# Hybrid transformer layers: sparse attention, convolution, gated linear attention, feed-forward blocks

A Trainium2 kernel in raw Bass, and a series of changes to it. Each change is traced through the code, then its result is given.

The sync queue streams weight panels into two `raw` slots, ScalarE and VectorE split each into a high and a low part, and TensorE forms each panel product as three matmuls per block into four PSUM banks that `bank_free` recycles. Attention runs as 16 units: two branches `b`, four heads `r` and two groups `g`. For each unit TensorE writes scores to banks `3 * g` to `3 * g + 2`, VectorE adds the bias and takes the maximum, ScalarE exponentiates in `s_sb`, and TensorE transposes the result through `ps[6]` and `ps[7]`. ScalarE and VectorE copy the transposes into `pt`, and TensorE multiplies them with `v_tm` into `ps[7]`. Hand-counted semaphores order all of this: `pt_ready` rises by three per unit, `pt_a` by two starting from 1, and `pt_v`, `pv_ready` and `pv_out` by one.

## The inputs

The reference program's inputs, by name, type and shape:

~~~text
x: float32 [1, 512, 1024]
mix_norm: float32 [2, 1024]
ffn_norm: float32 [2, 1024]
nsa_w_in: float32 [1, 1024, 1816]
cmp_pos_k: float32 [1, 32, 64]
cmp_pos_v: float32 [1, 32, 64]
cmp_k_w1: float32 [1, 2048, 128]
cmp_k_w2: float32 [1, 128, 64]
cmp_v_w1: float32 [1, 2048, 128]
cmp_v_w2: float32 [1, 128, 64]
pool_w: float32 [1, 4, 128, 128]
pool_scale: float32 [1, 512]
mix_w_out: float32 [1, 1024, 1024]
conv_w_pw1: float32 [1, 1024, 2048]
conv_b_pw1: float32 [1, 2048]
conv_w_dw: float32 [1, 31, 1024]
conv_b_dw: float32 [1, 1024]
conv_ln_g: float32 [1, 1024]
conv_ln_b: float32 [1, 1024]
conv_w_pw2: float32 [1, 1024, 1024]
conv_b_pw2: float32 [1, 1024]
ffn_w_gate: float32 [2, 1024, 2816]
ffn_w_up: float32 [2, 1024, 2816]
ffn_w_down: float32 [2, 2816, 1024]
final_norm: float32 [1024]
p_2: float32 [1, 1, 512, 256]
ln1_g_2: float32 [1, 1024]
w_in_2: float32 [1, 1024, 3088]
w_gate_up_2: float32 [1, 16, 256]
b_gate_2: float32 [1, 256]
conv_w_2: float32 [1, 3, 512]
gn_g_2: float32 [1, 128]
w_out_2: float32 [1, 1024, 1024]
ln2_g_2: float32 [1, 1024]
w_gate_upffn_2: float32 [1, 1024, 5632]
w_down_2: float32 [1, 2816, 1024]
ln3_g_2: float32 [1, 1024]
w_ple_gate_2: float32 [1, 1024, 1024]
w_ple_proj_2: float32 [1, 256, 1024]
lnf_g_2: float32 [1024]
~~~

## The kernel

This version passes the check below. Parts that the changes do not touch are left out, as marked.

~~~python
from contextlib import ExitStack
import concourse.bass as bass
from concourse import mybir
F32 = mybir.dt.float32
F32R = mybir.dt.float32r
ALU = mybir.AluOpType
ACT = mybir.ActivationFunctionType
AXX = mybir.AxisListType.X
P = 128
S = 512
TB = S // P
D = 1024
KD = D // P
SLOT = 2048
NH, GR, HPG, DH = 8, 2, 4, 64
NCMP = 31
NCP = 32
FH = 2816
KF = FH // P
KHALF = KF // 2
IN1 = 1816
CONV = 31
CPAD = CONV - 1
PPAD = 16
CH = 64
NCH = S // CH
GH, GDK, GDV = 4, 64, 128
LEVELS = (32, 16, 8, 4, 2, 1)
PHASES = [
# ... lines 30 to 41 left out
NPANEL, NTILE = _n, _t
PARAMS = [("mix_norm", 16), ("ffn_norm", 16), ("final_norm", 8), ("ln1_g_2", 8), ("ln2_g_2", 8), ("ln3_g_2", 8),
          ("lnf_g_2", 8), ("pool_scale", 4), ("conv_b_pw1", 16), ("conv_b_dw", 8), ("conv_ln_g", 8),
          ("conv_ln_b", 8), ("conv_b_pw2", 8), ("b_gate_2", 2), ("gn_g_2", 1)]
COL = {}
# ... lines 47 to 54 left out
NORMS = [COL["mix_norm"], COL["ffn_norm"], COL["mix_norm"] + 8, COL["ffn_norm"] + 8, COL["final_norm"],
# ... lines 56 to 58 left out
OFF = {3: 0, 2: 512, 0: 896, 1: 1024}
class Chain:
    def __init__(self, eng, sem):
        self.eng, self.sem, self.base, self.j = eng, sem, 0, 0
    def link(self, ins):
        ins.then_inc(self.sem, 1)
        self.j += 1
        self.eng.wait_ge(self.sem, self.base + self.j)
    def loop(self, i, per):
        self.before = self.base + self.j
        self.base, self.j, self.per = i * per + self.before, 0, per
    def done(self, count):
        assert self.j == self.per, self.j
        self.base, self.j = self.before + count * self.per, 0
def program(nc, t):
    ctx = ExitStack()
    with ctx:
        def sb(name, shape, dt=F32):
            return ctx.enter_context(nc.sbuf_tensor(name, shape, dt))
        sems = {}
        def sem(name):
            if name not in sems:
                sems[name] = ctx.enter_context(nc.semaphore(name))
            return sems[name]
# ... lines 83 to 100 left out
        def region(parts):
            got = []
            with ExitStack() as r:
                for name, shape, dt in parts:
                    got.append(r.enter_context(nc.sbuf_tensor(name, shape, dt)))
            return got
# ... lines 107 to 142 left out
        ps = [ctx.enter_context(nc.psum_tensor(f"ps{i}", [P, S], F32)) for i in range(8)]
# ... lines 144 to 146 left out
        def bank(tile):
            return ps[tile % 4]
        block = ctx.enter_context(nc.Block())
        @block.sync
        def _(sp):
            def load(n, slot, halves):
                if not (isinstance(n, int) and n < 2):
                    sp.wait_ge(split_done, n - 1)
                for dst, src in halves:
                    sp.dma_start(dst, src).then_inc(raw_full[slot], 16)
            def slot8(s):
                return raw[:, s].rearrange("p (k j c) -> p k j c", k=KD, j=2)
            def cols256(w, c0, s):
                v = w.rearrange("(k p) n -> p k n", p=P)
                r = raw[:, s].rearrange("p (k c) -> p k c", k=KD)
                return [(r[:, 0:4, :], v[:, 0:4, c0]), (r[:, 4:8, :], v[:, 4:8, c0])]
            def pair(w, c0, c1, s):
                v = w.rearrange("(k p) n -> p k n", p=P)
                r = slot8(s)
                return [(r[:, :, 0, :], v[:, :, c0]), (r[:, :, 1, :], v[:, :, c1])]
            def straight(name, count, halves):
                for i in range(count):
                    n = N0[name] + i
                    load(n, n % 2, halves(i, n % 2))
            def looped(name, count, halves):
                with sp.Fori(0, count // 2) as i:
                    for j in range(2):
                        n = N0[name] + j
                        load(2 * i + n, n % 2, halves(2 * i + j, n % 2))
# ... lines 176 to 183 left out
            for j, name in enumerate(("kvc", "kvs", "kvw")):
                straight(name, 1, lambda i, s: cols256(w, bass.ds(512 + 256 * j, 256), s))
            straight("gate", 1, lambda i, s: [
                (slot8(s)[:, a:a + 4, 0, 0:24], w.rearrange("(k p) n -> p k n", p=P)[:, a:a + 4, 1280:1304])
                for a in (0, 4)])
            straight("u", 2, lambda i, s: cols256(w, bass.ds(1304 + 256 * i, 256), s))
            for name in ("ck", "cv"):
                w1 = t["cmp_k_w1" if name == "ck" else "cmp_v_w1"][0].rearrange("(k p) n -> p k n", p=P)
                straight(name, 1, lambda i, s: [
                    (raw[:, s].rearrange("p (k c) -> p k c", c=P)[:, a:a + 8], w1[:, a:a + 8]) for a in (0, 8)])
            straight("pool", 1, lambda i, s: [
                (raw[:, s, 0:512].rearrange("p (g e) -> p g e", g=4)[:, a:a + 2],
                 t["pool_w"][0].rearrange("g c e -> c g e")[:, a:a + 2]) for a in (0, 2)])
            looped("mix", 4, lambda i, s: cols256(t["mix_w_out"][0], bass.ds(i * 256, 256), s))
            def ffn(up, dn, wg, wu, wd, off):
                looped(up, KF, lambda i, s: pair2(wg, bass.ds(i * 128, 128), wu, bass.ds(off + i * 128, 128), s))
                wdv = wd.rearrange("(h k p) n -> p h k n", p=P, h=2)
                r = [raw[:, s, 0:KHALF * P].rearrange("p (k c) -> p k c", k=KHALF) for s in range(2)]
                n = N0[dn]
                with sp.Fori(0, KD) as m:
                    for h in range(2):
                        s = (n + h) % 2
                        load(2 * m + n + h, s, [
                            (r[s][:, 0:6, :], wdv[:, h, 0:6, bass.ds(m * P, P)]),
                            (r[s][:, 6:KHALF, :], wdv[:, h, 6:KHALF, bass.ds(m * P, P)])])
            def pair2(wa, c0, wb, c1, s):
                r = slot8(s)
                return [(r[:, :, 0, :], wa.rearrange("(k p) n -> p k n", p=P)[:, :, c0]),
                        (r[:, :, 1, :], wb.rearrange("(k p) n -> p k n", p=P)[:, :, c1])]
            ffn("up1", "dn1", t["ffn_w_gate"][0], t["ffn_w_up"][0], t["ffn_w_down"][0], 0)
            w = t["conv_w_pw1"][0]
            looped("pw1", 8, lambda i, s: pair(w, bass.ds(i * 128, 128), bass.ds(i * 128 + D, 128), s))
            looped("pw2", 4, lambda i, s: cols256(t["conv_w_pw2"][0], bass.ds(i * 256, 256), s))
            ffn("up2", "dn2", t["ffn_w_gate"][1], t["ffn_w_up"][1], t["ffn_w_down"][1], 0)
            w2 = t["w_in_2"][0]
            straight("qk2", 2, lambda i, s: cols256(w2, bass.ds(256 * i, 256), s))
            straight("v2", 2, lambda i, s: cols256(w2, bass.ds(512 + 256 * i, 256), s))
            straight("g2", 2, lambda i, s: cols256(w2, bass.ds(1024 + 256 * i, 256), s))
            straight("glr", 1, lambda i, s: [
                (slot8(s)[:, a:a + 4, 0, 0:16], w2.rearrange("(k p) n -> p k n", p=P)[:, a:a + 4, 1536:1552])
                for a in (0, 4)])
            straight("cb2", 2, lambda i, s: cols256(w2, bass.ds(1552 + 256 * i, 256), s))
            looped("ccx", 4, lambda i, s: pair(w2, bass.ds(i * 128 + 2064, 128), bass.ds(i * 128 + 2576, 128), s))
            looped("mix2", 4, lambda i, s: cols256(t["w_out_2"][0], bass.ds(i * 256, 256), s))
            ffn("up3", "dn3", t["w_gate_upffn_2"][0], t["w_gate_upffn_2"][0], t["w_down_2"][0], FH)
            def ple(i, s):
                r = raw[:, s, 0:1280].rearrange("p (k c) -> p k c", c=P)
                return [(r[:, 0:8], t["w_ple_gate_2"][0].rearrange("(k p) n -> p k n", p=P)[:, :, bass.ds(i * P, P)]),
                        (r[:, 8:10], t["w_ple_proj_2"][0].rearrange("(k p) n -> p k n", p=P)[:, :, bass.ds(i * P, P)])]
# ... lines 233 to 238 left out
        def _(pool):
# ... lines 240 to 259 left out
                             (cvalid[:, :, :], t["cvalid"]), (dist[:, :], t["dist"]), (slopes[:, :], t["slopes"]),
                             (pinv[:, :], t["pinv"])):
                pool.dma_start(dst, src).then_inc(sem("att_consts"), 16)
            pool.wait_ge(sem("att_consts"), 16 * 7)
            pool.wait_ge(sem("att_zero"), 1)
            own = Chain(pool, sem("pool_seq"))
            def stage(u, r, g, first):
                if not first:
                    pool.wait_ge(sem("s_ready"), u - 1)
                    pool.wait_ge(sem("nmax_ready"), u - 1)
                h = slice(g * DH, (g + 1) * DH)
                own.link(pool.tensor_copy(slope_st[:, g:g + 1], slopes[:, bass.ds(r + g * HPG, 1)]))
                own.link(pool.tensor_copy(q_st[h, :], q_sb[h, bass.ds(r, 1), :]))
                pool.tensor_tensor(biast[:, g, :], dist[:, :], slope_st[:, g:g + 1].broadcast_to([P, S]), ALU.mult)\
                    .then_inc(sem("staged"), 1)
            def stage_rest(b):
                with pool.Fori(0, HPG - 1) as r:
                    own.loop(r, 2 * GR)
                    for g in range(GR):
                        stage(2 * r + (8 * b + g + 2), r + 1, g, False)
                    own.done(HPG - 1)
            pool.wait_ge(bank_free, T0["q"] + 8)
            for g in range(GR):
                stage(g, 0, g, True)
            for gi in range(4):
                pool.wait_ge(bank_free, T0["u"] + gi + 5)
                src, lo, w = up[:, gi], 0, 2 << gi
                for lev in range(gi + 1):
                    step = 1 << lev
                    lo += step
                    dst = wsum[:, lev % 2]
                    own.link(pool.tensor_tensor(dst[:, lo:], src[:, lo:], src[:, lo - step:PPAD + S - step], ALU.add))
                    src = dst
                pool.tensor_scalar(src[:, PPAD + w:], src[:, PPAD + w:], 1.0 / w, None, ALU.mult)
                own.link(pool.tensor_tensor(src[:, PPAD:PPAD + w], src[:, PPAD:PPAD + w], pinv[:, 0:w], ALU.mult))
                pool.tensor_tensor(up[:, gi, PPAD:], src[:, PPAD:], up[:, gi, PPAD:], ALU.subtract)\
                    .then_inc(sem("d_ready"), 1)
                pool.wait_ge(sem("d_ready"), gi + 1)
            stage_rest(0)
            for g in range(GR):
                stage(8 + g, 0, g, False)
            stage_rest(1)
            pool.wait_ge(bank_free, T0["qk2"] + 4)
            pool.dma_start(wgu[:, :], t["w_gate_up_2"][0]).then_inc(sem("gla_consts"), 16)
            pool.dma_start(glm[:, :, :], t["glm"]).then_inc(sem("gla_consts"), 16)
            pool.memset(scan1[:, :], 1.0).then_inc(sem("gla_set"), 1)
            pool.memset(ccx[:, :, 0:2], 0.0).then_inc(sem("gla_set"), 1)
            pool.wait_ge(sem("gla_set"), 2)
            pool.memset(scan1[:, :].rearrange("p (c t) -> p c t", t=CH)[:, :, 0:1], 0.0).then_inc(sem("gla_set"), 1)
            pool.wait_ge(panel_done, N0["ple"])
            pool.dma_start(ptok[:, :, :], t["p_2"][0, 0].rearrange("(b p) c -> p b c", p=P))\
                .then_inc(sem("p_in"), 16)
        @block.scalar
        def _(act):
            seq = Chain(act, sem("act_seq"))
            def hi(n, i=0):
                act.wait_ge(raw_full[n % 2], 32 * i + 32 * (n // 2 + 2))
                if n >= 2:
                    act.wait_ge(panel_done, 2 * i + (n - 1))
                act.activation(whi[:, n % 2], raw[:, n % 2], ACT.Copy).then_inc(hi_done, 1)
            def square(q, k, src, kk=None):
                if q or k >= 2:
                    act.wait_ge(sem("sq_added"), k + (8 * q - 1))
                act.activation(sq[:, (k if kk is None else kk) % 2], src, ACT.Square).then_inc(sem("sq_ready"), 1)
            def cast(dst, src, name, scale=1.0):
                act.activation(dst, src, ACT.Copy, scale=scale).then_inc(sem(name), 1)
            def gain(q, k):
                return par[:, bass.ds(NORMS[q] + k, 1)]
            def root(q):
                act.wait_ge(sem("sumsq"), q + 1)
                act.activation(rstd[:, :], ps[4][:, :], ACT.Sqrt, bias=(eps5 if q == LN else eps6)[:, :],
                               scale=1.0 / D).then_inc(sem("std_ready"), 1)
# ... lines 332 to 350 left out
            for j, name in enumerate(("ck", "cv")):
                act.wait_ge(sem("cmp_set"), j + 1)
                if j:
                    act.wait_ge(panel_done, N0["cv"])
                cast(cmp_hi[:, :, :], cmpf[:, :, :], "cmp_hi")
                hi(N0[name] + 1)
                act.wait_ge(bank_free, T0[name] + 5)
                act.activation(ghid[:, j], t1[:, j, 0:62], ACT.Gelu_apprx_tanh).then_inc(sem("ghid_ready"), 1)
            act.wait_ge(sem("c_shifted"), 1)
            act.activation(s_sb[:, 0, 0:1024], s_sb[:, 0, 0:1024], ACT.Exp).then_inc(sem("c_exp"), 1)
            act.wait_ge(sem("c_pv"), 2)
            act.activation(acc[:, 1], ps[1][:, :], ACT.Copy)
            act.wait_ge(sem("c_pv"), 4)
            act.activation(acc[:, 3], ps[3][:, :], ACT.Copy).then_inc(sem("pt_a"), 1)
            def exps(u, g):
                act.wait_ge(sem("nmax_ready"), u + 1)
                for qb in range(TB):
                    w = (qb + 1) * P
                    e = s_sb[:, g, OFF[qb]:OFF[qb] + w]
                    ins = act.activation(e, e, ACT.Exp, bias=nmx[:, g, qb:qb + 1], accum_out=sm[:, g, qb:qb + 1])
                ins.then_inc(sem("p_ready"), 1)
            def copy_pt(u):
                act.wait_ge(sem("pt_ready"), 3 * u + 1)
                act.wait_ge(sem("pv_ready"), u + 1)
                act.activation(pt[:, 0:512], ps[6][:, :], ACT.Copy).then_inc(sem("pt_a"), 1)
                act.wait_ge(sem("pt_ready"), 3 * u + 3)
                act.activation(pt[:, 1024:1280], ps[6][:, 0:256], ACT.Copy).then_inc(sem("pt_a"), 1)
            for b in range(2):
                for g in range(GR):
                    exps(8 * b + g, g)
                with act.Fori(0, HPG - 1) as r:
                    for g in range(GR):
                        copy_pt(2 * r + (8 * b + g))
                        exps(2 * r + (8 * b + g + 2), g)
                for g in range(GR):
                    copy_pt(8 * b + 6 + g)
            for gi in range(4):
                act.wait_ge(sem("d_ready"), gi + 1)
                cast(act_hi[:, 4 + gi], up[:, gi, PPAD:], "d_hi")
            hi(N0["pool"] + 1)
            for k in range(4):
                act.wait_ge(sem("oT_ready"), k + 1)
                cast(act_hi[:, k], ps[4 + k][:, :], "o_hi")
            for gi in range(4):
                act.wait_ge(bank_free, T0["pool"] + gi + 5)
                cast(act_hi[:, 4 + gi], t1[:, gi % 2], "y_hi")
            def late(q, name, extra=None):
                for i in range(4):
                    hi(N0[name] + i + 1)
                    for k in (2 * i, 2 * i + 1):
                        act.wait_ge(bank_free, T0[name] + k + 5)
                        square(q, k, x[:, k])
                act.wait_ge(panel_done, N0[name] + 4)
                for k in range(KD):
                    cast(act_hi[:, k], x[:, k], f"xhi{q}", gain(q, k))
            late(FFN1, "mix")
            def ffn(f, q, up_, dn, qn):
# ... lines 408 to 481 left out
            for h in range(GH):
                act.wait_ge(sem("go_sum"), h + 1)
                act.wait_ge(sem("go_rstd"), h) if h else None
                act.activation(t3[:, h % 2], ps[h][:, :], ACT.Sqrt, bias=eps6[:, :], scale=1.0 / GDV)\
                    .then_inc(sem("go_std"), 1)
# ... lines 487 to 497 left out
            def ple(i, j, more):
                if more:
                    hi(N0["ple"] + j + 1, i)
                act.wait_ge(bank_free, 4 * i + (T0["ple"] + 2 * j + 5))
                act.activation(t3[:, j], t1[:, j], ACT.Sigmoid).then_inc(sem("ple_sig"), 1)
                act.wait_ge(sem("ple_x"), 2 * i + (j + 1))
                square(OUT, 2 * i + j, x[:, bass.ds(2 * i + j, 1), :], j)
# ... lines 505 to 511 left out
        def _(pe):
            def mm3(out, lhs, rhs, start, stop):
                pe.matmul(out, lhs[0], rhs[0], start=start, stop=False)
                pe.matmul(out, lhs[0], rhs[1], start=False, stop=False)
                return pe.matmul(out, lhs[1], rhs[0], start=False, stop=stop)
            def slot(n, k, width=256, c0=0):
                a = slice(k * width + c0, k * width + c0 + P)
                return whi[:, n % 2, a], wlo[:, n % 2, a]
            def act_k(k):
                return act_hi[:, k], act_lo[:, k]
            def tile(T, i4, lhs, rhs, ks, sig, start=True, stop=True, act_wait=None):
                if start:
                    pe.wait_ge(bank_free, i4 + (T + 1))
                for k in ks:
                    if act_wait:
                        pe.wait_ge(sem(act_wait), k + 1)
                    ins = mm3(bank(T)[:, :], lhs(k), rhs(k), start and k == ks[0], stop and k == ks[-1])
                ins.then_inc(sig, 1)
            def panel2(name, j, i=0, lhs=None, act_wait=None, after=None):
                n, T = N0[name] + j, T0[name] + 2 * j
                pe.wait_ge(split_done, 2 * i + (n + 1))
                for c in range(2):
                    f = lhs(n, c) if lhs else (lambda k: slot(n, k, 256, c * P))
                    tile(T + c, 4 * i, f, act_k, range(KD), panel_done if c else tile_done,
                         act_wait=act_wait if c == 0 else None)
                    if c == 0 and after:
                        after()
            def sumsq(q):
                pe.wait_ge(sem("sq_added"), 8 * q + 8)
                pe.matmul(ps[4][:, :], ones[:, :], sqacc[:, :], start=True, stop=True).then_inc(sem("sumsq"), 1)
            pe.wait_ge(sem("ident_in"), 16)
            pe.wait_ge(sem("x_in"), 16 * TB)
# ... lines 544 to 555 left out
            for i in range(2):
                panel2("q", i, act_wait=f"act{MIX}" if i == 0 else None,
                       after=(lambda: sumsq(MIX)) if i == 0 else None)
            panel2("kvc", 0)
            for br, name in enumerate(("kvs", "kvw")):
# ... lines 561 to 566 left out
            pe.wait_ge(split_done, n + 1)
            tile(T0["gate"], 0, lambda k: slot(n, k), act_k, range(KD), panel_done)
            panel2("u", 0)
            pe.wait_ge(sem("gate_sig"), 1)
# ... lines 571 to 574 left out
            for j, name in enumerate(("ck", "cv")):
# ... lines 576 to 584 left out
                if j == 0:
                    pe.matmul(ps[4][0:DH, 0:62], w2c[:, 0], ghid[:, 0], start=True, stop=True)\
                        .then_inc(sem("kcmp_ready"), 1)
                else:
                    for g in range(GR):
                        ins = pe.matmul(ps[5][0:NCMP, g * DH:(g + 1) * DH], ghid[:, 1, g * NCMP:(g + 1) * NCMP],
                                        w2c[:, 1], start=True, stop=True)
                    ins.then_inc(sem("vcmp_ready"), 1)
            pe.wait_ge(sem("kbd_ready"), 1)
            pe.wait_ge(sem("vbd_ready"), 1)
            pe.wait_ge(bank_free, T0["pool"] + 4)
            for b in range(TB):
                for r in range(HPG):
                    out = ps[b // 2][:, (b % 2) * 256:(b % 2 + 1) * 256].rearrange("p (g r n) -> p g r n", g=GR, r=HPG)
                    ins = pe.matmul(out[:, :, r, :], q_sb[:, r, b * P:(b + 1) * P], kbd[:, :],
                                    start=True, stop=True)
            ins.then_inc(sem("c_scores"), 1)
            pe.wait_ge(sem("c_probs"), 1)
            for g in range(GR):
                for b in range(TB):
                    ins = pe.transpose(ps[6 + g][:, b * P:(b + 1) * P],
                                       s_sb[:, 0, b * 256 + g * P:b * 256 + (g + 1) * P], ident[:, :])
            ins.then_inc(sem("c_pT"), 1)
            pe.wait_ge(sem("c_pT_copied"), 1)
            for b in range(TB):
                for g in range(GR):
                    ins = pe.matmul(ps[b][:, g * 256:(g + 1) * 256], pc_t[:, g, b * P:(b + 1) * P], vbd[:, g],
                                    start=True, stop=True)
                ins.then_inc(sem("c_pv"), 1)
            def scores(u, b, g):
                pe.wait_ge(sem("staged"), u + 1)
                h = slice(g * DH, (g + 1) * DH)
                for qb, bk, c in ((3, 0, 0), (2, 1, 0), (0, 1, 384), (1, 2, 0)):
                    ins = pe.matmul(ps[3 * g + bk][:, c:c + (qb + 1) * P], q_st[h, qb * P:(qb + 1) * P],
                                    k_sb[h, b, 0:(qb + 1) * P], start=True, stop=True)
                ins.then_inc(sem("s_ready"), 1)
            def output(u, b, g):
                def pT(kb, bk, c):
                    for qb in range(kb, TB):
                        o = OFF[qb] + kb * P
                        ins = pe.transpose(ps[bk][:, c + (qb - kb) * P:c + (qb - kb + 1) * P],
                                           s_sb[:, g, o:o + P], ident[:, :])
                    return ins
                pe.wait_ge(sem("p_ready"), u + 1)
                pe.wait_ge(sem("pt_a"), 2 * u + 1)
                pT(0, 6, 0).then_inc(sem("pt_ready"), 1)
                pe.wait_ge(sem("pv_out"), u + 1)
                pT(1, 7, 0)
                pT(3, 7, 384).then_inc(sem("pt_ready"), 1)
                pe.wait_ge(sem("pt_a"), 2 * u + 2)
                pT(2, 6, 0).then_inc(sem("pt_ready"), 1)
                pe.wait_ge(sem("pt_v"), u + 1)
                pe.wait_ge(sem("pt_a"), 2 * u + 3)
                start_of = {0: 0, 1: 512, 3: 896, 2: 1024}
                for qb in range(TB):
                    for kb in range(qb + 1):
                        o = start_of[kb] + (qb - kb) * P
                        ins = pe.matmul(ps[7][:, qb * DH:(qb + 1) * DH], pt[:, o:o + P],
                                        v_tm[:, b, kb, g * DH:(g + 1) * DH], start=kb == 0, stop=kb == qb)
                ins.then_inc(sem("pv_ready"), 1)
            pe.wait_ge(sem("c_done"), 1)
            pe.wait_ge(sem("pt_a"), 1)
            for b in range(2):
                for g in range(GR):
                    scores(8 * b + g, b, g)
                with pe.Fori(0, HPG - 1) as r:
                    for g in range(GR):
                        output(2 * r + (8 * b + g), b, g)
                        scores(2 * r + (8 * b + g + 2), b, g)
                for g in range(GR):
                    output(8 * b + 6 + g, b, g)
            n = N0["pool"]
            pe.wait_ge(split_done, n + 1)
            for gi in range(4):
                pe.wait_ge(sem("d_lo"), gi + 1)
                pe.wait_ge(bank_free, T0["pool"] + gi + 1)
                ins = mm3(bank(T0["pool"] + gi)[:, :], slot(n, gi, P), act_k(4 + gi), True, True)
            ins.then_inc(panel_done, 1)
            pe.wait_ge(sem("pv_out"), 17)
            for k in range(4):
                for b in range(TB):
                    ins = pe.transpose(ps[4 + k][:, b * P:(b + 1) * P], acc[:, b, k * P:(k + 1) * P], ident[:, :])
                ins.then_inc(sem("oT_ready"), 1)
            pe.wait_ge(sem("o_lo"), 4)
            pe.wait_ge(sem("y_lo"), 4)
            with pe.Fori(0, 2) as i:
                for j in range(2):
                    panel2("mix", j, i)
            def ffn(f, q, up_, dn):
                panel2(up_, 0, act_wait=f"act{q}", after=lambda: sumsq(q))
                panel2(up_, 1)
                with pe.Fori(1, KF // 2) as i:
# ... lines 677 to 679 left out
                with pe.Fori(0, 2) as i:
                    for j in range(4):
                        for h in range(2):
                            m = n + 2 * j + h
                            pe.wait_ge(split_done, 8 * i + (m + 1))
                            pe.wait_ge(sem("hidden_lo"), KF * f + KHALF * (h + 1))
                            tile(T + j, 4 * i, lambda k: slot(m, k, P),
                                 lambda k: (hid_hi[:, h * KHALF + k], hid_lo[:, h * KHALF + k]),
                                 range(KHALF), panel_done, start=h == 0, stop=h == 1)
            ffn(0, FFN1, "up1", "dn1")
            panel2("pw1", 0, act_wait=f"act{CONVIN}", after=lambda: sumsq(CONVIN))
            panel2("pw1", 1)
            with pe.Fori(1, 4) as i:
                for j in range(2):
                    panel2("pw1", j, i)
            pe.wait_ge(sem("zsum_ready"), 1)
            pe.matmul(ps[5][:, :], ones[:, :], zsum[:, :], start=True, stop=True).then_inc(sem("zmean_ready"), 1)
            sumsq(LN)
            panel2("pw2", 0, act_wait="zlo")
# ... lines 699 to 703 left out
            sumsq(FINAL)
            panel2("qk2", 0, act_wait=f"act{GLAIN}", after=lambda: sumsq(GLAIN))
            panel2("qk2", 1)
            for name in ("v2", "g2"):
# ... lines 708 to 710 left out
            pe.wait_ge(split_done, n + 1)
            tile(T0["glr"], 0, lambda k: slot(n, k), act_k, range(KD), panel_done)
            pe.wait_ge(bank_free, T0["g2"] + 4)
            for w in range(TB):
# ... lines 715 to 721 left out
            for c in range(2):
                pe.wait_ge(sem("v2_copied"), c + 1)
                pe.matmul(ps[4 + c][:, :], wgu[:, c * P:(c + 1) * P], glr[:, :], start=True, stop=True)\
                    .then_inc(sem("logit_mm"), 1)
            with pe.Fori(0, 2) as i:
                for j in range(2):
                    panel2("ccx", j, i)
            def head(h):
                return slice((h % 2) * GDK, (h % 2 + 1) * GDK), h // 2, (h % 2) * 2 + h // 2
            pe.wait_ge(bank_free, T0["mix2"] + 4)
            for h in range(GH):
                part, c, a = head(h)
                for w in range(TB):
                    ins = pe.matmul(ps[a][:, w * P:(w + 1) * P], k2[part, c, w * P:(w + 1) * P],
                                    q2[part, c, w * P:(w + 1) * P], start=True, stop=True)
                ins.then_inc(sem("self_scores"), 1)
            for lev, m in enumerate(LEVELS):
# ... lines 739 to 779 left out
            for h in range(GH):
                pe.wait_ge(sem("osq_ready"), h + 1)
                pe.matmul(ps[h][:, :], ones[:, :], osq, start=True, stop=True).then_inc(sem("go_sum"), 1)
            pe.wait_ge(sem("go_lo"), GH)
            pe.wait_ge(sem("yc_lo"), 4)
# ... lines 785 to 788 left out
            def ple(i, j, **kw):
                n, T = N0["ple"] + j, T0["ple"] + 2 * j
                pe.wait_ge(split_done, 2 * i + (n + 1))
                tile(T, 4 * i, lambda k: slot(n, k, P), act_k, range(KD), tile_done, act_wait=kw.get("act_wait"))
                if kw.get("act_wait"):
                    sumsq(PLE)
# ... lines 795 to 820 left out
        def _(ve):
            seq = Chain(ve, sem("dve_seq"))
            def lo(n, i=0):
                ve.wait_ge(hi_done, 2 * i + (n + 1))
                ve.tensor_tensor(wlo[:, n % 2], raw[:, n % 2], whi[:, n % 2].bitcast(F32), ALU.subtract)\
                    .then_inc(split_done, 1)
            def first(name, j, i=0):
                ve.wait_ge(tile_done, 2 * i + (F0[name] + j + 1))
                return bank(T0[name] + 2 * j)
            def second(name, j, i=0):
                ve.wait_ge(panel_done, 2 * i + (N0[name] + j + 1))
                return bank(T0[name] + 2 * j + 1)
            def scaled(dst, src, parts=slice(0, P)):
                ve.tensor_tensor(dst, src[parts, :], rstd[parts, :], ALU.mult).then_inc(bank_free, 1)
            def add_square(q, k, kk=None):
                ve.wait_ge(sem("sq_ready"), k + (8 * q + 1))
                if q or k:
                    ve.wait_ge(sem("sq_added"), k + 8 * q)
                ve.tensor_tensor(sqacc[:, :], sqacc[:, :], sq[:, (k if kk is None else kk) % 2], ALU.add)\
                    .then_inc(sem("sq_added"), 1)
            def gain(q, k):
                return par[:, bass.ds(NORMS[q] + k, 1)]
            def low(dst, src, high, wait, count, sig, scale=None):
                ve.wait_ge(sem(wait), count)
                if scale is None:
                    ve.tensor_tensor(dst, src, high.bitcast(F32), ALU.subtract).then_inc(sem(sig), 1)
                else:
                    ve.scalar_tensor_tensor(out=dst, in0=src, scalar=scale, in1=high.bitcast(F32), op0=ALU.mult,
                                            op1=ALU.subtract).then_inc(sem(sig), 1)
            def low_norm(q, k):
                low(act_lo[:, k], x[:, k], act_hi[:, k], f"xhi{q}", k + 1, f"act{q}", gain(q, k))
            def inv(q):
                ve.wait_ge(sem("std_ready"), q + 1)
                ve.memset(sqacc[:, :], 0.0)
                seq.link(ve.reciprocal(rstd[:, :], rstd[:, :]))
# ... lines 856 to 884 left out
            def spread(j):
                for g in range(GR):
                    for odd in range(2):
                        ins = ve.tensor_copy(c2[odd * DH:(odd + 1) * DH, g, 0:S - odd],
                                             kvc[g * DH:(g + 1) * DH, j, odd:S])
                seq.link(ins)
            def blocks(j):
                pos = par[:, COL["cmp_pos_v" if j else "cmp_pos_k"]:][:, 0:16]
                for g in range(GR):
                    for h in range(2):
                        src = c2[:, g, 16 * h:16 * h + 16 * NCMP].rearrange("p (n l b) -> p l n b", l=8, b=2)[:, :, :, 0]
                        ins = ve.tensor_tensor(cmpf[:, 8 * h:8 * h + 8, g * NCMP:(g + 1) * NCMP], src,
                                               pos[:, 8 * h:8 * h + 8].unsqueeze(2).broadcast_to([P, 8, NCMP]),
                                               ALU.add)
                ins.then_inc(sem("cmp_set"), 1)
            spread(0)
            blocks(0)
            for br, name in enumerate(("kvs", "kvw")):
                lo(N0[name] + 1)
                scaled(k_sb[:, br], first(name, 0))
                src = second(name, 0)
                scaled(vf[:, br], src)
# ... lines 907 to 914 left out
            for c in range(2):
                scaled(up[:, c, PPAD:], (second if c else first)("u", 0))
            ve.wait_ge(sem("gT_ready"), 1)
            seq.link(ve.tensor_copy(g_tm[:, :, :].rearrange("p b c -> p (b c)"), ps[7][:, 0:TB * 24]))
            lo(N0["u"] + 2)
            for c in range(2):
                scaled(up[:, 2 + c, PPAD:], (second if c else first)("u", 1))
            low(cmp_lo[:, :, :], cmpf[:, :, :], cmp_hi[:, :, :], "cmp_hi", 1, "cmp_lo")
            spread(1)
# ... lines 924 to 949 left out
            def over(v):
                return v.unsqueeze(2).broadcast_to([P, 32, NCP])
# ... lines 952 to 970 left out
                ve.wait_ge(sem("c_pv"), b + 1)
                ins = ve.tensor_copy(acc[:, b], ps[b][:, :])
            ins.then_inc(sem("c_done"), 1)
            ve.wait_ge(sem("c_done"), 1)
            ve.wait_ge(sem("pt_a"), 1)
            def softmax(u, g):
                ve.wait_ge(sem("s_ready"), u + 1)
                ve.wait_ge(sem("staged"), u + 1)
                ve.memset(nmx[:, g, :], 0.0)
                for qb, bk, c in ((3, 0, 0), (2, 1, 0), (0, 1, 384), (1, 2, 0)):
                    w = (qb + 1) * P
                    ins = ve.tensor_tensor_reduce(s_sb[:, g, OFF[qb]:OFF[qb] + w], ps[3 * g + bk][:, c:c + w],
                                                  biast[:, g, S - w:S], 1.0, -3e38, ALU.add, ALU.max,
                                                  mx[:, g, qb:qb + 1])
                seq.link(ins)
                ve.tensor_scalar(nmx[:, g, :], mx[:, g, :], -1.0, None, ALU.mult).then_inc(sem("nmax_ready"), 1)
            def output(u, r, b, g):
                ve.wait_ge(sem("p_ready"), u + 1)
                seq.link(ve.reciprocal(rec[:, :], sm[:, g, :]))
                seq.link(ve.tensor_tensor(rg[:, :].unsqueeze(2), rec[:, :].unsqueeze(2),
                                          g_tm[:, :, bass.ds(3 * r + (12 * g + 1 + b), 1)], ALU.mult))
                ve.wait_ge(sem("pt_ready"), 3 * u + 2)
                ve.tensor_copy(pt[:, 512:1024], ps[7][:, :]).then_inc(sem("pt_v"), 1)
                ve.wait_ge(sem("pv_ready"), u + 2)
                seq.link(ve.tensor_tensor(otmp[:, :, :], ps[7][:, 0:TB * DH].rearrange("p (b d) -> p b d", b=TB),
                                          rg[:, :].unsqueeze(2).broadcast_to([P, TB, DH]), ALU.mult))
                o = acc[:, :, bass.ds(DH * r + g * HPG * DH, DH)]
                ve.tensor_tensor(o, o, otmp[:, :, :], ALU.add).then_inc(sem("pv_out"), 1)
                ve.wait_ge(sem("pv_out"), u + 2)
            for b in range(2):
                for g in range(GR):
                    softmax(8 * b + g, g)
                with ve.Fori(0, HPG - 1) as r:
                    seq.loop(r, 8)
                    for g in range(GR):
                        output(2 * r + (8 * b + g), r, b, g)
                        softmax(2 * r + (8 * b + g + 2), g)
                    seq.done(HPG - 1)
                for g in range(GR):
                    output(8 * b + 6 + g, HPG - 1, b, g)
            for gi in range(4):
                low(act_lo[:, 4 + gi], up[:, gi, PPAD:], act_hi[:, 4 + gi], "d_hi", gi + 1, "d_lo")
            lo(N0["pool"] + 1)
            for k in range(4):
                low(act_lo[:, k], ps[4 + k][:, :], act_hi[:, k], "o_hi", k + 1, "o_lo")
            ve.wait_ge(panel_done, N0["pool"] + 1)
            for gi in range(4):
                if gi >= 2:
                    ve.wait_ge(sem("y_hi"), gi - 1)
                ve.tensor_scalar(t1[:, gi % 2], bank(T0["pool"] + gi)[:, :],
                                 par[:, COL["pool_scale"] + gi:COL["pool_scale"] + gi + 1], None, ALU.mult)\
                    .then_inc(bank_free, 1)
                low(act_lo[:, 4 + gi], t1[:, gi % 2], act_hi[:, 4 + gi], "y_hi", gi + 1, "y_lo")
            def late(q, name, bias=None):
                for i in range(4):
                    lo(N0[name] + i + 1)
                    for c in range(2):
                        k = 2 * i + c
                        src = (second if c else first)(name, i)
                        if bias is None:
                            ve.tensor_tensor(x[:, k], x[:, k], src[:, :], ALU.add).then_inc(bank_free, 1)
                        else:
# ... lines 1033 to 1038 left out
            def ffn(f, q, up_, dn, qn):
                inv(q)
                with ve.Fori(0, KF // 2) as i:
                    for j in range(2):
                        lo(N0[up_] + j + 1, i)
                        scaled(t1[:, j], first(up_, j, i))
                        scaled(t2[:, j], second(up_, j, i))
                        ve.wait_ge(sem("silu_ready"), 2 * i + (KF * f + j + 1))
# ... lines 1047 to 1070 left out
            with ve.Fori(0, 4) as i:
                seq.loop(i, 2 * CONV)
                for j in range(2):
                    m = 2 * i + j
                    lo(N0["pw1"] + j + 1, i)
                    seq.link(ve.tensor_copy(wtap[:, j].unsqueeze(2), taps_of[:, :, bass.ds(m, 1)]))
                    scaled(t1[:, j], first("pw1", j, i))
                    scaled(t2[:, j], second("pw1", j, i))
                    ve.wait_ge(sem("glu_sig"), 2 * i + (j + 1))
# ... lines 1080 to 1250 left out
            def ple(i, j, more):
                if more:
                    lo(N0["ple"] + j + 1, i)
                scaled(t1[:, j], first("ple", j, i))
                src = second("ple", j, i)
                ve.wait_ge(sem("ple_sig"), 2 * i + (j + 1))
                ve.tensor_tensor(t2[:, j], src[:, :], t3[:, j], ALU.mult).then_inc(bank_free, 1)
                ve.wait_ge(bank_free, 4 * i + (T0["ple"] + 2 * j + 6))
                xk = x[:, bass.ds(2 * i + j, 1), :]
                ve.tensor_tensor(xk, xk, t2[:, j], ALU.add).then_inc(sem("ple_x"), 1)
                add_square(OUT, 2 * i + j, j)
# ... lines 1262 to 1274 left out
_CONSTS = ["ident", "dist", "slopes", "cbias", "cvalid", "pinv", "glm"]
_INS = ["x", "mix_norm", "ffn_norm", "nsa_w_in", "cmp_pos_k", "cmp_pos_v", "cmp_k_w1", "cmp_k_w2", "cmp_v_w1",
# ... lines 1277 to 1305 left out
def kernel(**inputs):
# ... lines 1307 to 1312 left out
    for name in _INS + _CONSTS:
        a = _np.ascontiguousarray(consts[name] if name in consts else inputs[name])
        arrays[f"in_{name}_dram"] = a
        tensors[name] = nc.dram_tensor(f"in_{name}_dram", a.shape, mybir.dt.from_np(a.dtype), kind="ExternalInput").ap()
    tensors["out"] = nc.dram_tensor("out_0_dram", (1, S, D), F32, kind="ExternalOutput").ap()
# ... lines 1318 to 1321 left out
~~~

## The check

Each version is built for the chip and then run in the instruction-level simulator with its race detector on. The run must end, and the outputs must be finite and agree with the reference within bounds. A version can fail by a data race (a PSUM bank conflict among them), a semaphore race, a deadlock, NaN or inf, wrong values, a read of memory that it has not written, or a refusal by the build. The simulator fills memory that was never written with NaN and refuses most reads of bytes that still belong to an earlier tile.

## Change 1, to the kernel above

~~~diff
--- before.py
+++ after.py
@@ -369,7 +369,7 @@
                     e = s_sb[:, g, OFF[qb]:OFF[qb] + w]
                     ins = act.activation(e, e, ACT.Exp, bias=nmx[:, g, qb:qb + 1], accum_out=sm[:, g, qb:qb + 1])
                 ins.then_inc(sem("p_ready"), 1)
-            def copy_pt(u):
+            def copy_pt(u, g):
                 act.wait_ge(sem("pt_ready"), 3 * u + 1)
                 act.wait_ge(sem("pv_ready"), u + 1)
                 act.activation(pt[:, 0:512], ps[6][:, :], ACT.Copy).then_inc(sem("pt_a"), 1)
@@ -380,10 +380,10 @@
                     exps(8 * b + g, g)
                 with act.Fori(0, HPG - 1) as r:
                     for g in range(GR):
-                        copy_pt(2 * r + (8 * b + g))
+                        copy_pt(2 * r + (8 * b + g), g)
                         exps(2 * r + (8 * b + g + 2), g)
                 for g in range(GR):
-                    copy_pt(8 * b + 6 + g)
+                    copy_pt(8 * b + 6 + g, g)
             for gi in range(4):
                 act.wait_ge(sem("d_ready"), gi + 1)
                 cast(act_hi[:, 4 + gi], up[:, gi, PPAD:], "d_hi")
@@ -611,14 +611,16 @@
                     ins = pe.matmul(ps[b][:, g * 256:(g + 1) * 256], pc_t[:, g, b * P:(b + 1) * P], vbd[:, g],
                                     start=True, stop=True)
                 ins.then_inc(sem("c_pv"), 1)
-            def scores(u, b, g):
+            def scores(u, b, g, first=False):
                 pe.wait_ge(sem("staged"), u + 1)
                 h = slice(g * DH, (g + 1) * DH)
                 for qb, bk, c in ((3, 0, 0), (2, 1, 0), (0, 1, 384), (1, 2, 0)):
+                    if qb == 1 and not first:
+                        pe.wait_ge(sem("pt_a"), 2 * u - 1)
                     ins = pe.matmul(ps[3 * g + bk][:, c:c + (qb + 1) * P], q_st[h, qb * P:(qb + 1) * P],
                                     k_sb[h, b, 0:(qb + 1) * P], start=True, stop=True)
                 ins.then_inc(sem("s_ready"), 1)
-            def output(u, b, g):
+            def output(u, b, g, then=None):
                 def pT(kb, bk, c):
                     for qb in range(kb, TB):
                         o = OFF[qb] + kb * P
@@ -628,11 +630,12 @@
                 pe.wait_ge(sem("p_ready"), u + 1)
                 pe.wait_ge(sem("pt_a"), 2 * u + 1)
                 pT(0, 6, 0).then_inc(sem("pt_ready"), 1)
+                pT(2, 3 * g + 2, 256).then_inc(sem("pt_ready"), 1)
                 pe.wait_ge(sem("pv_out"), u + 1)
                 pT(1, 7, 0)
                 pT(3, 7, 384).then_inc(sem("pt_ready"), 1)
-                pe.wait_ge(sem("pt_a"), 2 * u + 2)
-                pT(2, 6, 0).then_inc(sem("pt_ready"), 1)
+                if then:
+                    then()
                 pe.wait_ge(sem("pt_v"), u + 1)
                 pe.wait_ge(sem("pt_a"), 2 * u + 3)
                 start_of = {0: 0, 1: 512, 3: 896, 2: 1024}
@@ -646,11 +649,10 @@
             pe.wait_ge(sem("pt_a"), 1)
             for b in range(2):
                 for g in range(GR):
-                    scores(8 * b + g, b, g)
+                    scores(8 * b + g, b, g, True)
                 with pe.Fori(0, HPG - 1) as r:
                     for g in range(GR):
-                        output(2 * r + (8 * b + g), b, g)
-                        scores(2 * r + (8 * b + g + 2), b, g)
+                        output(2 * r + (8 * b + g), b, g, lambda: scores(2 * r + (8 * b + g + 2), b, g))
                 for g in range(GR):
                     output(8 * b + 6 + g, b, g)
             n = N0["pool"]
@@ -989,7 +991,7 @@
                 seq.link(ve.reciprocal(rec[:, :], sm[:, g, :]))
                 seq.link(ve.tensor_tensor(rg[:, :].unsqueeze(2), rec[:, :].unsqueeze(2),
                                           g_tm[:, :, bass.ds(3 * r + (12 * g + 1 + b), 1)], ALU.mult))
-                ve.wait_ge(sem("pt_ready"), 3 * u + 2)
+                ve.wait_ge(sem("pt_ready"), 3 * u + 3)
                 ve.tensor_copy(pt[:, 512:1024], ps[7][:, :]).then_inc(sem("pt_v"), 1)
                 ve.wait_ge(sem("pv_ready"), u + 2)
                 seq.link(ve.tensor_tensor(otmp[:, :, :], ps[7][:, 0:TB * DH].rearrange("p (b d) -> p b d", b=TB),
~~~

The change moves the `pT(2, ...)` transposes to `ps[3 * g + 2]`, passes `g` to `copy_pt`, issues the next `scores` inside `output`, and raises VectorE's `pt_ready` threshold. Two things are to be checked: whether the second copy in `copy_pt` reads the bank that holds the `pT(2, ...)` result, and whether the `pt_a` wait in `scores` keeps `ps[3 * g + 2]` intact until that copy ends.

`pT(2, 3 * g + 2, 256)` puts the transposes of key block 2, for query blocks 2 and 3, in columns 256 to 511 of `ps[3 * g + 2]`. The second copy in `copy_pt` is still `act.activation(pt[:, 1024:1280], ps[6][:, 0:256], ACT.Copy)`. In this version `output` writes to `ps[6]` only `pT(0, 6, 0)`, whose first 256 columns are key block 0 for query blocks 0 and 1. The copy waits at `3 * u + 3`, which `pT(3, 7, 384)` supplies, so it runs and takes those columns.

The nested `scores` is for unit `u + 2`, so its wait `2 * u - 1` becomes `2u + 3`, the count after ScalarE's second copy of unit `u`. The wait stands before the `qb == 1` matmul, the one that writes `ps[3 * g + 2]`. The order holds, but the copy it protects reads another bank.

`start_of` gives key block 2 the offset 1024. The matmuls for `qb` 2 and 3 with `kb` 2 therefore multiply `v_tm` block 2 by probabilities of query blocks 0 and 1 over key block 0. Rows 256 to 511 of the attention output are wrong.

Verdict: it gives wrong values.

Result: the version gave wrong values.

~~~text
output 0 (1, 512, 1024): relative error 1.677e-01 (under 2e-2 is asked for); farthest at (0, 303, 202): 0.31024613976478577 for -1.677058458328247
~~~

## Change 2, to the kernel above

~~~diff
--- before.py
+++ after.py
@@ -989,7 +989,7 @@
                 seq.link(ve.reciprocal(rec[:, :], sm[:, g, :]))
                 seq.link(ve.tensor_tensor(rg[:, :].unsqueeze(2), rec[:, :].unsqueeze(2),
                                           g_tm[:, :, bass.ds(3 * r + (12 * g + 1 + b), 1)], ALU.mult))
-                ve.wait_ge(sem("pt_ready"), 3 * u + 2)
+                ve.wait_ge(sem("pt_ready"), 3 * u + 3)
                 ve.tensor_copy(pt[:, 512:1024], ps[7][:, :]).then_inc(sem("pt_v"), 1)
                 ve.wait_ge(sem("pv_ready"), u + 2)
                 seq.link(ve.tensor_tensor(otmp[:, :, :], ps[7][:, 0:TB * DH].rearrange("p (b d) -> p b d", b=TB),
~~~

The change makes VectorE's `output` wait for `pt_ready` at `3 * u + 3` instead of `3 * u + 2` before copying `ps[7]` into `pt`. Two things are to be checked: whether TensorE and ScalarE can bring `pt_ready` to `3 * u + 3` without the `pt_v` increment that follows this wait, and whether `ps[7]` still holds the `pT(1, ...)` and `pT(3, ...)` results when the copy runs.

In unit `u` TensorE raises `pt_ready` to `3 * u + 1` after `pT(0, 6, 0)`, to `3 * u + 2` after `pT(3, 7, 384)` and to `3 * u + 3` after `pT(2, 6, 0)`. Before the third group it waits for `pt_a` at `2 * u + 2`, ScalarE's first copy, which needs `pt_ready` at `3 * u + 1` and `pv_ready` at `u + 1`, a count given before unit `u`'s own increment. Any `exps` that ScalarE issues before that copy uses a `softmax` that VectorE issues before this `output`. TensorE's `pv_out` wait at `u + 1` is met before unit `u`'s own increment, and its `pt_v` wait comes behind the third group, so the threshold is reached without it.

`pT(1, 7, 0)` fills columns 0 to 383 of `ps[7]` and `pT(3, 7, 384)` fills 384 to 511. The third group writes `ps[6]`. The next write to `ps[7]` is the `v_tm` matmul, behind `pe.wait_ge(sem("pt_v"), u + 1)`, which VectorE's copy itself satisfies. The Trainium skill's TensorE page states that matmuls complete in program order, so `3 * u + 3` covers both groups. The copy finds a complete bank that no engine is writing.

Verdict: it passes the check.

Result: the version passed the check.

## Change 3, on top of change 2

~~~diff
--- before.py
+++ after.py
@@ -369,21 +369,21 @@
                     e = s_sb[:, g, OFF[qb]:OFF[qb] + w]
                     ins = act.activation(e, e, ACT.Exp, bias=nmx[:, g, qb:qb + 1], accum_out=sm[:, g, qb:qb + 1])
                 ins.then_inc(sem("p_ready"), 1)
-            def copy_pt(u):
+            def copy_pt(u, g):
                 act.wait_ge(sem("pt_ready"), 3 * u + 1)
                 act.wait_ge(sem("pv_ready"), u + 1)
                 act.activation(pt[:, 0:512], ps[6][:, :], ACT.Copy).then_inc(sem("pt_a"), 1)
-                act.wait_ge(sem("pt_ready"), 3 * u + 3)
-                act.activation(pt[:, 1024:1280], ps[6][:, 0:256], ACT.Copy).then_inc(sem("pt_a"), 1)
+                act.wait_ge(sem("pt_ready"), 3 * u + 2)
+                act.activation(pt[:, 1024:1280], ps[3 * g + 2][:, 256:512], ACT.Copy).then_inc(sem("pt_a"), 1)
             for b in range(2):
                 for g in range(GR):
                     exps(8 * b + g, g)
                 with act.Fori(0, HPG - 1) as r:
                     for g in range(GR):
-                        copy_pt(2 * r + (8 * b + g))
+                        copy_pt(2 * r + (8 * b + g), g)
                         exps(2 * r + (8 * b + g + 2), g)
                 for g in range(GR):
-                    copy_pt(8 * b + 6 + g)
+                    copy_pt(8 * b + 6 + g, g)
             for gi in range(4):
                 act.wait_ge(sem("d_ready"), gi + 1)
                 cast(act_hi[:, 4 + gi], up[:, gi, PPAD:], "d_hi")
@@ -611,14 +611,16 @@
                     ins = pe.matmul(ps[b][:, g * 256:(g + 1) * 256], pc_t[:, g, b * P:(b + 1) * P], vbd[:, g],
                                     start=True, stop=True)
                 ins.then_inc(sem("c_pv"), 1)
-            def scores(u, b, g):
+            def scores(u, b, g, first=False):
                 pe.wait_ge(sem("staged"), u + 1)
                 h = slice(g * DH, (g + 1) * DH)
                 for qb, bk, c in ((3, 0, 0), (2, 1, 0), (0, 1, 384), (1, 2, 0)):
+                    if qb == 1 and not first:
+                        pe.wait_ge(sem("pt_a"), 2 * u - 1)
                     ins = pe.matmul(ps[3 * g + bk][:, c:c + (qb + 1) * P], q_st[h, qb * P:(qb + 1) * P],
                                     k_sb[h, b, 0:(qb + 1) * P], start=True, stop=True)
                 ins.then_inc(sem("s_ready"), 1)
-            def output(u, b, g):
+            def output(u, b, g, then=None):
                 def pT(kb, bk, c):
                     for qb in range(kb, TB):
                         o = OFF[qb] + kb * P
@@ -628,11 +630,12 @@
                 pe.wait_ge(sem("p_ready"), u + 1)
                 pe.wait_ge(sem("pt_a"), 2 * u + 1)
                 pT(0, 6, 0).then_inc(sem("pt_ready"), 1)
+                pT(2, 3 * g + 2, 256).then_inc(sem("pt_ready"), 1)
                 pe.wait_ge(sem("pv_out"), u + 1)
                 pT(1, 7, 0)
                 pT(3, 7, 384).then_inc(sem("pt_ready"), 1)
-                pe.wait_ge(sem("pt_a"), 2 * u + 2)
-                pT(2, 6, 0).then_inc(sem("pt_ready"), 1)
+                if then:
+                    then()
                 pe.wait_ge(sem("pt_v"), u + 1)
                 pe.wait_ge(sem("pt_a"), 2 * u + 3)
                 start_of = {0: 0, 1: 512, 3: 896, 2: 1024}
@@ -646,11 +649,10 @@
             pe.wait_ge(sem("pt_a"), 1)
             for b in range(2):
                 for g in range(GR):
-                    scores(8 * b + g, b, g)
+                    scores(8 * b + g, b, g, True)
                 with pe.Fori(0, HPG - 1) as r:
                     for g in range(GR):
-                        output(2 * r + (8 * b + g), b, g)
-                        scores(2 * r + (8 * b + g + 2), b, g)
+                        output(2 * r + (8 * b + g), b, g, lambda: scores(2 * r + (8 * b + g + 2), b, g))
                 for g in range(GR):
                     output(8 * b + 6 + g, b, g)
             n = N0["pool"]
~~~

The change moves the `pT(2, ...)` transposes and their ScalarE copy to `ps[3 * g + 2]` and issues the next `scores` inside TensorE's `output`. Two things are to be checked: whether the `pt_a` wait in `scores` holds its write to `ps[3 * g + 2]` until that copy has finished, and whether `scores` inside `output` waits only on increments that do not depend on the rest of that `output`.

`pt_a` is 1 after the copy into `acc[:, 3]` and gains two per unit, so the second copy of unit `u` brings it to `2u + 3`. The nested `scores` is for unit `u + 2` with the same `g`; its `2 * u - 1` evaluates to `2(u + 2) - 1 = 2u + 3`. The wait precedes the `qb == 1` matmul, the only one with `bk` 2, so `ps[3 * g + 2]` is rewritten after ScalarE's read. The `first` calls for units 8 and 9 follow unit 7's `output`, which waited for `pt_a` at 17. The transposes start after `p_ready`, hence after `softmax` read that bank.

Nested `scores` also waits for `staged` at `u + 3`. GpSimd's `stage` needs `s_ready` and `nmax_ready` at `u + 1`, both from unit `u`'s own scores and `softmax`. ScalarE's copies need `pt_ready` at `3 * u + 1` and `3 * u + 2`, issued before `then()`, and `pv_ready` at `u + 1`, a count given before unit `u`'s own increment. `pT(3, 7, 384)`, also before `then()`, supplies VectorE's `3 * u + 3`. Unit `u`'s `pt_v` and closing `pv_ready` feed none of these, so the call returns.

Verdict: it passes the check.

Result: the version passed the check.
